# A change to a kernel

A Trainium2 kernel in raw Bass. Each change is traced through the code before it is run; then its result is given, and at the end why.

## The inputs

From the reference program:

~~~python
D_MODEL = 1024
BATCH = 1
SEQ = 256
DEPTH = 2
N_MIXERS = 2
DN_HEADS = 8
DN_HEAD_DIM = 128
DN_DIM = DN_HEADS * DN_HEAD_DIM
DN_CONV = 4
DN_CHUNK = 64
DN_IN = 4 * DN_DIM + 2 * DN_HEADS
MB_HEADS = 8
MB_HEAD_DIM = D_MODEL // MB_HEADS
MB_DIM = MB_HEADS * MB_HEAD_DIM
MB_BLOCK = 256
MB_TOPK = 3
MB_QCHUNK = 16
D_FF = 4 * D_MODEL
RMS_EPS = 1e-6
N_DN_LAYERS = (DEPTH + 1) // 2
N_MB_LAYERS = DEPTH // 2
DEPTH_2 = 1
CHUNK = 64
Q_BLOCK = 128
MEM_LEN = 256
HEAD_DIM = 64
BR_W = 512
N_BRANCH = 4
A_HEADS = BR_W // (2 * HEAD_DIM)
F_HEADS = BR_W // HEAD_DIM
CONV_W = BR_W
CONV_K = 31
SC_W = BR_W
SC_K = 3
IN_COLS = 3 * BR_W + (3 * BR_W + F_HEADS) + 2 * CONV_W + 3 * SC_W
X_HEADS = 4
X_HEAD_DIM = 128
X_W = X_HEADS * X_HEAD_DIM
D_FF_2 = 2816
FFN_K = 3
EPS = 1e-6
_drawn_inputs = setup_inputs
def setup_inputs(seed=0):
    out = dict(first_inputs(seed))
    for name, value in second_inputs(seed + 1).items():
        if name != "x":
            out[name + "_2"] = value
    return out
def setup_inputs(seed=0):
    import zlib
    import numpy as np
    out = dict(_drawn_inputs(seed))
    spreads = {}
    factors = {'dn_out_norm_g': 3.51,
     'b_fgt_2': 33.992,
     'lam_q1_2': 7.963,
     'lam_k1_2': 5.698,
     'lam_k2_2': 5.034,
     'diff_norm_2': 2.888,
     'b_glu_2': 8.0,
     'conv_dw_b_2': 4.078,
     'conv_ln_g_2': 2.929,
     'conv_ln_b_2': 8.0,
     'b_gate_2': 8.0,
     'ffn_dw_b_2': 3.634,
     'mlp_norm_g': 2.805}
    for name, (base, spread) in spreads.items():
        noise = np.random.default_rng([zlib.crc32(name.encode()), seed]).standard_normal(out[name].shape)
        drawn = base * np.exp(spread * noise) if base else spread * noise
        out[name] = __import__('jax').numpy.asarray(drawn.astype(out[name].dtype))
    for name, factor in factors.items():
        out[name] = (out[name] * factor).astype(out[name].dtype)
    return out
~~~

## The kernel

This version passes the check below. Parts that the changes do not touch are left out, as marked.

~~~python
from contextlib import ExitStack
import concourse.bass as bass
from concourse import mybir
F32 = mybir.dt.float32
F32R = mybir.dt.float32r
I32 = mybir.dt.int32
ALU = mybir.AluOpType
ACT = mybir.ActivationFunctionType
AX = mybir.AxisListType.X
P = 128
T = 256
NT = T // P
D = 1024
KT = D // P
# ... lines 15 to 19 left out
EPS = 1e-6
class Mark:
    def __init__(self, sem, value, step=0):
        self.sem, self.value, self.step = sem, value, step
# ... lines 24 to 26 left out
class Signal:
    def __init__(self, sem):
        self.sem, self.count = sem, 0
    def next(self):
        self.count += 1
        return Mark(self.sem, self.count)
    def many(self, n):
        return [self.next() for _ in range(n)]
    def loop(self, iterations, n):
        out = [Mark(self.sem, self.count + k + 1, n) for k in range(n)]
        self.count += n * iterations
        return out
class Use:
    def __init__(self, bank, n, step=0):
        self.bank, self.n, self.step, self.ps = bank, n, step, bank.ps
        self.filled, self.freed = bank.filled, bank.freed
# ... lines 43 to 47 left out
        self.ps, self.filled, self.freed, self.count = ps, filled, freed, 0
    def use(self):
        self.count += 1
        return Use(self, self.count - 1)
# ... lines 52 to 57 left out
        self.sem, self.n = sem, 0
# ... lines 59 to 61 left out
class Part:
    def __init__(self, pe=None, act=None, dve=None, pool=None, acc=None, ready=None, parts=None,
                 uba=None, uss=None, squares=None, on_d=None, y=None, pe_cum=None, dve_cum=None,
                 uc=None, last=None, pe_turn=None, act_copy=None):
        self.pe, self.act, self.dve, self.pool = pe, act, dve, pool
        self.acc, self.ready, self.parts = acc, ready, parts
        self.uba, self.uss, self.squares, self.on_d, self.y = uba, uss, squares, on_d, y
        self.pe_cum, self.dve_cum, self.uc, self.last = pe_cum, dve_cum, uc, last
        self.pe_turn, self.act_copy = pe_turn, act_copy
class Block:
    def __init__(self, U, use=None, dst=None, tokens=False, scale=1.0, uses=None):
        self.U, self.use, self.dst, self.tokens, self.scale, self.uses = U, use, dst, tokens, scale, uses
# ... lines 74 to 86 left out
        self.exp, self.turned, self.squares, self.y_hi = exp, turned, squares, y_hi
        self.max, self.normalise, self.scaled, self.y_lo = max, normalise, scaled, y_lo
        self.root = root
def build(nc, A, out):
    ctx = ExitStack()
    with ctx:
        def sb(name, shape, dt=F32, c=ctx):
            return c.enter_context(nc.sbuf_tensor(name, shape, dt))
        def sem(name):
            return ctx.enter_context(nc.semaphore(name))
# ... lines 97 to 99 left out
        xhi = sb("xhi", [P, KT, T], F32R)
        xlo = sb("xlo", [P, KT, T], F32R)
# ... lines 102 to 108 left out
        ones = sb("ones", [P, P])
        nones = sb("nones", [P, P])
        upper = sb("upper", [P, P])
# ... lines 112 to 116 left out
        sm = sb("sm", [P, 256])
# ... lines 118 to 126 left out
        for b in range(8):
            ps = ctx.enter_context(nc.psum_tensor(f"bank{b}", [P, 512], F32))
            banks.append(Bank(ps, sem(f"filled{b}"), sem(f"freed{b}")))
        G, O = banks[:4], banks[4:]
# ... lines 131 to 141 left out
        norm_kinds = [[Signal(sem(f"{kind}_{what}")) for what in ("sums", "means", "roots")]
# ... lines 143 to 182 left out
        def load(sp, U, src, n=0, i=0):
# ... lines 184 to 190 left out
        def split_hi(act, U, n=0, i=0):
            V = U + AHEAD
            if not n and V >= total_units:
                return
            s = V % RING
            r = V % RAW
            act.wait_ge(raw_in[r], 16 * (V // RAW + 1) + (16 * (n // RAW) * i if n else 0))
            if V >= RING:
                act.wait_ge(unit_begun, at_unit(V - RING + 2, n, i))
            nc.scalar.activation(whi[:, s, :], raw[:, r, :], ACT.Copy).then_inc(hi_ready, 1)
        def split_lo(dve, U, n=0, i=0):
            V = U + AHEAD
            if not n and V >= total_units:
                return
            s = V % RING
            dve.wait_ge(hi_ready, at_unit(V + 1, n, i))
            nc.vector.tensor_tensor(wlo[:, s, :], raw[:, V % RAW, :], f32(whi[:, s, :]),
                                    ALU.subtract).then_inc(lo_ready, 1)
# ... lines 209 to 222 left out
        def narrow_copy(act, use, n):
            act.wait_ge(use.filled, use.n + 1)
            nc.scalar.activation(head_rows[0:n, 0:T], use.ps[0:n, 0:T], ACT.Copy).then_inc(use.freed, 1)
# ... lines 226 to 234 left out
        def gemm_features(pe, U, use, ahi, alo, n=0, i=0, kts=KT, wk0=0, begins=True, norm=None):
            s = U % RING
            pe.wait_ge(lo_ready, at_unit(U + 1, n, i))
            if use.n:
                pe.wait_ge(use.freed, use.at(i))
            wh, wl = wview(whi, s, KT), wview(wlo, s, KT)
            order = [(f, k) for f in range(2) for k in range(kts)]
            if norm:
                order = [(f, k) for half in range(2) for f in range(2) for k in range(4 * half, 4 * half + 4)]
            for f, k in order:
                if norm and f == 0 and k % 4 == 0:
                    for use_ in (norm.parts[k // 4], norm.parts[2 + k // 4]):
                        pe.wait_ge(use_.freed, use_.n + 1)
                fs = slice(f * P, (f + 1) * P)
                ins = mm3(pe, use.ps[:, f * T:(f + 1) * T], wh[:, wk0 + k, fs], wl[:, wk0 + k, fs],
                          ahi[:, k, :], alo[:, k, :], f == 0 and k == 0,
                          f == 1 and k == kts - 1, begins and f == 0 and k == 0)
            ins.then_inc(use.filled, 1)
        def features_part(pe, U, use, ahi, alo, first, last):
            s = U % RING
            if first == 0:
                pe.wait_ge(lo_ready, U + 1)
                if use.n:
                    pe.wait_ge(use.freed, use.n)
            wh, wl = wview(whi, s, KT), wview(wlo, s, KT)
            for n in range(first, last):
                f, k = n // KT, n % KT
                fs = slice(f * P, (f + 1) * P)
                ins = mm3(pe, use.ps[:, f * T:(f + 1) * T], wh[:, k, fs], wl[:, k, fs], ahi[:, k, :], alo[:, k, :],
                          n == 0, n == 2 * KT - 1, n == 0)
            if last == 2 * KT:
                ins.then_inc(use.filled, 1)
# ... lines 267 to 279 left out
        def gemm_rows(pe, U, uses, ahi, alo, first=False, last=False, n=0, i=0):
# ... lines 281 to 285 left out
            for k, t in order:
                ts = slice(t * P, (t + 1) * P)
                for c in range(2):
                    cs = slice(c * 512, (c + 1) * 512)
# ... lines 290 to 297 left out
        def gemm_rows_by_tile(pe, Us, uses, operands, ready, first=False, between=None):
            for t in range(NT):
                ts = slice(t * P, (t + 1) * P)
                for n, U in enumerate(Us):
# ... lines 302 to 308 left out
                    for k in range(2):
                        for c in range(2):
                            cs = slice(c * 512, (c + 1) * 512)
# ... lines 312 to 324 left out
        mhalf = sb("mhalf", [P, 32])
# ... lines 326 to 414 left out
        def transposed_norm(src, g_ap, src_ready, dst_hi, dst_lo):
# ... lines 416 to 450 left out
            def act_part(act, q):
                act.wait_ge(uses[q].filled, uses[q].n + 1)
                nc.scalar.activation(part(dst_hi, q), ps4(q), ACT.Copy).then_inc(hi[q].sem, 1)
# ... lines 454 to 469 left out
        def add_rows(uses):
            def dve_tile(dve, t):
                for c in range(2):
                    use = uses[2 * t + c]
                    dve.wait_ge(use.filled, use.n + 1)
                    hs = h[:, t, c * 512:(c + 1) * 512]
                    nc.vector.tensor_tensor(hs, use.ps[:, :], hs, ALU.add).then_inc(use.freed, 1)
# ... lines 477 to 550 left out
        def dve_hand_over(dve, add, norm, last, kv=None):
# ... lines 552 to 671 left out
        HN = 8
        qkv = extra[:, 96:96 + 6144].rearrange("p (f t) -> p f t", f=24)
        zt = common[:, 0:2048].rearrange("p (f t) -> p f t", f=8)
        sq = common[:, 2048:6144].rearrange("p (f t) -> p f t", f=16)
# ... lines 676 to 695 left out
        beta, gg, gcum, egc = (sm[:, 32 + 16 * j:48 + 16 * j].rearrange("p (t n) -> p t n", t=2) for j in range(4))
        rsq = sm[:, 96:128]
        rq, rk = (rsq[:, 16 * j:16 * j + 16].rearrange("p (t n) -> p t n", t=2) for j in range(2))
        tmp = [sm[:, 128 + 16 * j:144 + 16 * j].rearrange("p (t n) -> p t n", t=2) for j in range(5)]
        nbk, nbek, kdec = (sm[:, 208 + 16 * j:224 + 16 * j].rearrange("p (t n) -> p t n", t=2) for j in range(3))
        sso, fo = (smo[:, 16 * j:16 * j + 16].rearrange("p (t n) -> p t n", t=2) for j in range(2))
        msn = smo[:, 32:64]
        def deltanet_in(norm):
            W = A["dn_w_in"][0]
# ... lines 705 to 721 stand in the diff
                        narrow_product(pe, una)
                    elif u == 2:
                        narrow_turn(pe, una, uba, 16)
# ... lines 725 to 746 stand in the diff
                                                     ACT.Silu).then_inc(silus[u].sem, 1)
            def act_square(act, u):
                act.wait_ge(silus[u].sem, silus[u].value)
                s2 = slice(2 * u, 2 * u + 2)
                nc.scalar.activation(sq[:, s2, :], qkv[:, s2, :], ACT.Square).then_inc(squares[u].sem, 1)
            def act_in(act):
                for u in range(12):
                    split_hi(act, units[u])
# ... lines 755 to 776 left out
                    if u >= 8:
# ... lines 778 to 780 left out
                        for hd in range(4):
                            n = 4 * (c // 2) + hd
# ... lines 783 to 789 stand in the diff
            def dve_scalars(dve, u):
                if u == 3:
                    dve.wait_ge(uba.filled, uba.n + 1)
                    nc.vector.tensor_copy(sm[:, 0:32], uba.ps[:, 0:32]).then_inc(uba.freed, 1)
                    dve.wait_ge(uba.freed, uba.n + 1)
                    link(dve, nc.vector.tensor_tensor(tmp[1], ba[:, :, 8:16], bc3(dtb, 2), ALU.add))
                    link(dve, nc.vector.tensor_scalar(tmp[2], tmp[1], -1.0, None, ALU.mult))
                    link(dve, nc.vector.tensor_tensor(tmp[2], tmp[2], tmp[1], ALU.max))
                    nc.vector.tensor_scalar(tmp[1], tmp[1], 0.0, None, ALU.max).then_inc(z_d.sem, 1)
                elif u == 5:
# ... lines 800 to 806 left out
                    link(dve, nc.vector.tensor_tensor(tmp[2], tmp[2], tmp[0], ALU.subtract))
                    link(dve, nc.vector.tensor_tensor(tmp[1], tmp[1], tmp[2], ALU.add))
                elif u == 7:
                    dve.wait_ge(l1.sem, l1.value)
                    link(dve, nc.vector.tensor_tensor(tmp[1], tmp[1], tmp[4], ALU.add))
                    dve.wait_ge(al.sem, al.value)
                    link(dve, nc.vector.tensor_tensor(tmp[1], tmp[1], bc3(alog, 2), ALU.mult))
# ... lines 814 to 827 stand in the diff
                    dve.wait_ge(first_tap[u].sem, first_tap[u].value)
                    for j in (2, 1, 0):
                        for f in range(2):
# ... lines 831 to 838 left out
                                ins.then_inc(uses[u].freed, 1)
                            else:
# ... lines 841 to 849 stand in the diff
            act.wait_ge(b.use.filled, b.use.n + 1)
# ... lines 851 to 878 stand in the diff
            z_silu = Signal(sem("dn_z_silu")).next()
            o_ss, o_ms, o_rt = (Signal(sem(n_)).many(2) for n_ in ("dn_o_squares", "dn_o_means", "dn_o_roots"))
            on_d = [Signal(sem(f"dn_on{g}")).many(2) for g in range(2)]
            y_hi, y_lo = ([Signal(sem(f"dn_y_{w}{g}")).many(2) for g in range(2)] for w in ("hi", "lo"))
            q_d = Signal(sem("dn_qs")).many(2)
# ... lines 884 to 896 left out
            def four(pe, use, lhs, rhs):
                free(pe, use)
                for hd in range(4):
                    ins = pe.matmul(blk(use, hd), lhs(hd), rhs(hd), start=(hd == 0), stop=(hd == 3),
                                    skip_group_check=True)
# ... lines 902 to 907 left out
            def pe_z(pe, j, a, b):
                features_part(pe, z[j].U, z[j].use, xhi, xlo, a, b)
            def pe_decays(pe, c):
# ... lines 911 to 919 stand in the diff
                free(pe, uRB[c])
                pe.matmul(uRB[c].ps[:, :], ones[:, :], flat(dgb[c]), start=True, stop=True).then_inc(uRB[c].filled, 1)
            def pe_turn_first(pe, c):
                pe.wait_ge(b_done[c].sem, b_done[c].value)
                turn_four(pe, uT[c], lambda hd: xt[c][:, hd, :])
# ... lines 925 to 950 stand in the diff
                    for c in range(4):
                        use = lv[s - 1][c][2] if s else uT[c]
# ... lines 953 to 961 left out
            def pe_output(pe):
# ... lines 963 to 991 left out
                for g in range(2):
                    pe_z(pe, 3, 10 * g, 10 + 6 * g)
                    for pr in range(2):
                        pe.wait_ge(on_d[g][pr].sem, on_d[g][pr].value)
# ... lines 996 to 1000 left out
                        ins.then_inc(uY[g][pr].filled, 1)
# ... lines 1002 to 1005 left out
            def act_exp(act, c):
                act.wait_ge(uD[c].filled, uD[c].n + 1)
                if c >= 2:
                    act.wait_ge(uG[c - 2].freed, uG[c - 2].n + 1)
                nc.scalar.activation(flat(dk[c % 2]), uD[c].ps[:, :], ACT.Exp).then_inc(uD[c].freed, 1)
            def act_keys(act, c):
                g, t = CH[c]
                act.wait_ge(nbk_d.sem, nbk_d.value)
                for hd in range(4):
                    n = 4 * g + hd
                    ins = nc.scalar.activation(dgb[c][:, hd, :], ident[:, :], ACT.Copy, scale=nbk[:, t, n:n + 1])
                ins.then_inc(keys_spread[c].sem, 1)
            def act_ident(act, c):
                act.wait_ge(uG[c].freed, uG[c].n + 1)
                nc.scalar.activation(xt[c], bc3(ident[:, :], 4), ACT.Copy).then_inc(ident_in[c].sem, 1)
            def act_turned(act, c, use):
                act.wait_ge(use.filled, use.n + 1)
# ... lines 1023 to 1030 stand in the diff
                act_exp(act, 2)
# ... lines 1032 to 1046 stand in the diff
                    for c in range(4):
                        use = lv[s][c][0]
                        act.wait_ge(use.filled, use.n + 1)
                        nc.scalar.activation(flat(yb[c]), use.ps[:, :], ACT.Copy).then_inc(use.freed, 1)
                    if s < 2:
                        split_hi(act, z[s].U)
                    elif s == 2:
# ... lines 1054 to 1059 stand in the diff
            def act_copy(act, dst, use):
                act.wait_ge(use.filled, use.n + 1)
                nc.scalar.activation(flat(dst), use.ps[:, :], ACT.Copy).then_inc(use.freed, 1)
            def act_output_squares(act, g, t):
                for hd in range(4):
                    n = 4 * g + hd
                    ins = nc.scalar.activation(trash[g][t][:, hd, :], on[g][t][:, hd, :], ACT.Square,
                                               scale=rq[:, t, n:n + 1], accum_out=sso[:, t, n:n + 1])
# ... lines 1068 to 1073 stand in the diff
                        n = 4 * g + hd
                        ins = nc.scalar.activation(kd[g][:, hd, :], blk(uK[g], hd), ACT.Copy,
                                                   scale=kdec[:, 0, n:n + 1])
                    ins.then_inc(uK[g].freed, 1)
                for g in range(2):
                    act_copy(act, uu[g][0], uU0[g])
                for g in range(2):
                    act_copy(act, st[g], uS[g])
                    act_copy(act, on[g][0], uO0[g])
                act.wait_ge(uO0[0].freed, uO0[0].n + 1)
                act_output_squares(act, 0, 0)
                for g in range(2):
# ... lines 1086 to 1102 stand in the diff
                act_levels(act)
                act_output(act)
            parts = [[(hhi[:, pr], hlo[:, pr]) for pr in range(2)],
                     [(xhi[:, 2 * pr:2 * pr + 2, :], xlo[:, 2 * pr:2 * pr + 2, :]) for pr in range(2)]]
            def ytmp(g, pr):
                return yt[g][:, 512 * pr:512 * pr + 512].rearrange("p (f t) -> p f t", f=2)
            def link(dve, ins):
# ... lines 1110 to 1117 stand in the diff
                dve.wait_ge(egc_a.sem, egc_a.value)
                nc.vector.tensor_tensor(nbek, nbk, egc, ALU.mult).then_inc(dve_self.sem, dve_self.add(1))
            def dve_matrices(dve, c):
                g, t = CH[c]
                dve.wait_ge(uD[c].freed, uD[c].n + 1)
                for hd in range(4):
                    n = 4 * g + hd
                    nc.vector.scalar_tensor_tensor(dk[c % 2][:, hd, :], dk[c % 2][:, hd, :], rk[:, t, n:n + 1], upper[:, :],
# ... lines 1126 to 1133 left out
            def dve_first(dve, c):
                dve.wait_ge(uG[c].freed, uG[c].n + 1)
                dve.wait_ge(uRB[c].filled, uRB[c].n + 1)
                nc.vector.tensor_tensor(flat(bm[c]), uRB[c].ps[:, :], flat(bm[c]), ALU.mult)\
                    .then_inc(uRB[c].freed, 1)
                dve.wait_ge(uRB[c].freed, uRB[c].n + 1)
                dve.wait_ge(ident_in[c].sem, ident_in[c].value)
                nc.vector.copy_predicated(xt[c], bc3(levels[:, 0, :].bitcast(I32), 4), bm[c]).then_inc(b_done[c].sem, 1)
            def dve_setup(dve):
                dve_scales(dve)
# ... lines 1144 to 1157 stand in the diff
                        use = lv[s][c][1]
                        dve.wait_ge(use.filled, use.n + 1)
                        nc.vector.copy_predicated(xt[c], bc3(levels[:, s + 1, :].bitcast(I32), 4),
                                                  use.ps[:, :].rearrange("p (h n) -> p h n", h=4)).then_inc(use.freed, 1)
                    if s < 2:
                        split_lo(dve, z[s].U)
# ... lines 1164 to 1169 left out
            def dve_output(dve):
# ... lines 1171 to 1173 left out
                for g in range(2):
# ... lines 1175 to 1181 left out
                    dve.wait_ge(uQS[g].filled, uQS[g].n + 1)
                    for hd in range(4):
# ... lines 1184 to 1190 stand in the diff
                    nc.vector.tensor_tensor(flat(on[g][1]), uO1[g].ps[:, :], flat(qs[g]), ALU.add)\
                        .then_inc(uO1[g].freed, 1)
                for g in range(2):
                    hs = slice(4 * g, 4 * g + 4)
# ... lines 1195 to 1200 stand in the diff
                        for e in range(2):
                            for t in range(NT):
                                hd = 2 * pr + e
# ... lines 1204 to 1220 stand in the diff
                split_lo(dve, z[3].U)
            def dve_f(dve):
# ... lines 1223 to 1225 left out
            def pool_first(pool):
                pool.wait_ge(una.freed, una.n + 1)
                for c in range(2):
                    nc.gpsimd.tensor_copy(xt[c], bc3(ident[:, :], 4)).then_inc(ident_in[c].sem, 1)
            def pool_f(pool):
                for g in range(2):
                    hs = slice(4 * g, 4 * g + 4)
                    pool.wait_ge(o_ms[g].sem, o_ms[g].value)
                    nc.gpsimd.tensor_tensor(fo[:, :, hs], fo[:, :, hs], mhalf[:, 0:8].rearrange("p (t n) -> p t n", t=2),
                                            ALU.pow).then_inc(o_rt[g].sem, 1)
            return Part(pe=pe_f, act=act_f, dve=dve_f, pool=pool_f, on_d=on_d[0], y=y_lo, parts=parts[0] + parts[1],
                        pe_turn=pool_first)
# ... lines 1238 to 1274 left out
        def block_copy(act, b):
            act.wait_ge(b.use.filled, b.use.n + 1)
            nc.scalar.activation(b.dst, b.use.ps[:, :], ACT.Copy, scale=b.scale).then_inc(b.use.freed, 1)
# ... lines 1278 to 1286 left out
        def attend(e, q_use, k_use, v_use, q, k, v, n_lane, kind, slopes=None, ydst=None,
# ... lines 1288 to 1339 left out
            def act_exp(act):
                for g_, group in enumerate(lane_groups):
                    act.wait_ge(m_neg[g_].sem, m_neg[g_].value)
                    for x in group:
                        for t, (a_, b_) in enumerate(segs):
                            src = us[x].ps[:, a_:b_] if full else buf[x][:, a_:b_]
                            c = 2 * x + t
                            ins = nc.scalar.activation(buf[x][:, a_:b_], src, ACT.Exp, bias=mcol[:, c:c + 1],
                                                       scale=scale, accum_out=scol[:, c:c + 1])
                            if full and t == 1:
                                ins.then_inc(us[x].freed, 1)
                    if not full:
                        ins.then_inc(e_done[g_].sem, 1)
# ... lines 1353 to 1382 left out
            def pe_turn(pe):
                for x in t_lanes:
                    pe.wait_ge(p_done[x // per].sem, p_done[x // per].value)
                    if ut[x].n:
                        pe.wait_ge(ut[x].freed, ut[x].n)
                    for _, _, a_, b_ in blocks:
                        ins = pe.transpose(ut[x].ps[:, b_:b_ + P], buf[x][:, a_:a_ + P], ident[:, :])
                    ins.then_inc(ut[x].filled, 1)
            def act_turn(act):
                for x in t_lanes:
                    act.wait_ge(ut[x].filled, ut[x].n + 1)
                    nc.scalar.activation(buf[x], ut[x].ps[:, 0:W_], ACT.Copy).then_inc(ut[x].freed, 1)
            def pe_values(pe):
                if v_use:
                    pe.wait_ge(v_use.freed, v_use.n + 1)
                for n, x in enumerate(t_lanes):
                    pe.wait_ge(ut[x].freed, ut[x].n + 1)
                    if kind == "diff":
# ... lines 1401 to 1403 left out
                        pe.matmul(u.ps[:, 0:P], buf[x][:, 0:P], v(n, 0), start=True, stop=True,
                                  skip_group_check=True)
                        pe.matmul(u.ps[:, P:2 * P], buf[x][:, P:2 * P], v(n, 0), start=True, stop=False,
                                  skip_group_check=True)
                        pe.matmul(u.ps[:, P:2 * P], buf[x][:, 2 * P:3 * P], v(n, 1), start=False,
                                         stop=True, skip_group_check=True).then_inc(u.filled, 1)
                        continue
                    if kind == "half":
                        u, pr = uv[x // 2], slice(64 * (x % 2), 64 * (x % 2) + 64)
# ... lines 1413 to 1427 left out
                    pe.matmul(o[:, 0:256], v(x, 0), buf[x][:, 0:256], start=True, stop=False,
                              skip_group_check=True)
                    if full:
                        ins = pe.matmul(o[:, 0:256], v(x, 1), buf[x][:, 256:512], start=False, stop=True,
                                        skip_group_check=True)
                    else:
                        ins = pe.matmul(o[:, P:2 * P], v(x, 1), buf[x][:, 256:384], start=False, stop=True,
                                        skip_group_check=True)
# ... lines 1436 to 1438 left out
            if kind != "diff":
                def act_y(act):
                    for n, u in enumerate(uv):
                        act.wait_ge(u.filled, u.n + 1)
                        nc.scalar.activation(ydst(0, n), u.ps[:, 0:w], ACT.Copy).then_inc(y_hi[n].sem, 1)
# ... lines 1444 to 1463 left out
            def pool_rt(pool):
# ... lines 1465 to 1468 left out
                nc.gpsimd.tensor_tensor(ra, msa, mhalf[:, 0:4], ALU.pow).then_inc(o_rt.sem, 1)
# ... lines 1470 to 1487 left out
            def act_y2(act):
                act.wait_ge(uy.filled, uy.n + 1)
                nc.scalar.activation(ydst(0, 0), uy.ps[:, :], ACT.Copy, scale=diff_g8).then_inc(y_hi[0].sem, 1)
                nc.scalar.activation(mx[:, 44:45], ra[:, 0:1], ACT.Copy).then_inc(y_hi[1].sem, 1)
            def dve_y2(dve):
                dve.wait_ge(y_hi[1].sem, y_hi[1].value)
                nc.vector.scalar_tensor_tensor(ydst(1, 0), uy.ps[:, :], diff_g8, f32(ydst(0, 0)),
                                                       ALU.mult, ALU.subtract).then_inc(uy.freed, 1)
# ... lines 1496 to 1578 left out
        def forget_gates(norm):
            un, ug, uc = O[0].use(), O[0].use(), O[1].use()
# ... lines 1581 to 1589 left out
            def pe_turn(pe):
                narrow_turn(pe, un, ug, 8)
            def act_copy(act):
                narrow_copy(act, un, 8)
            def pe_cum(pe):
                pe.wait_ge(f_d.sem, f_d.value)
                if uc.n:
                    pe.wait_ge(uc.freed, uc.n)
                pe.matmul(uc.ps[:, 0:8], upper[:, :], lf[:, 0:8], start=True, stop=True, skip_group_check=True)
                pe.matmul(uc.ps[:, 8:16], ones[:, :], lf[:, 0:8], start=True, stop=False, skip_group_check=True)
                pe.matmul(uc.ps[:, 8:16], upper[:, :], lf[:, 8:16], start=False, stop=True,
                                  skip_group_check=True).then_inc(uc.filled, 1)
# ... lines 1602 to 1608 left out
            def dve_f(dve):
                def link(ins):
                    ins.then_inc(dve_self.sem, dve_self.add(1))
                    dve.wait_ge(dve_self.sem, dve_self.n)
                pair = lam_in.rearrange("p (a b n) -> p a b n", a=2, b=2)
# ... lines 1614 to 1635 left out
                nc.vector.tensor_tensor(lf, lt[0], lt[3], ALU.subtract).then_inc(f_d.sem, 1)
            def dve_cum(dve):
                dve.wait_ge(uc.filled, uc.n + 1)
                nc.vector.tensor_copy(c_col, uc.ps[:, 0:16]).then_inc(uc.freed, 1)
            return Part(pe=pe_f, act=act_f, dve=dve_f, pe_cum=pe_cum, dve_cum=dve_cum, uc=uc, pe_turn=pe_turn,
                        act_copy=act_copy)
        def block2(norm, gates0):
# ... lines 1643 to 1665 left out
            ys_d, ys_h, ys_lo = (Signal(sem(n_)).next() for n_ in ("short_f32", "short_hi", "short_lo"))
# ... lines 1667 to 1697 left out
            def dve_short_lo(dve):
                dve.wait_ge(ys_h.sem, ys_h.value)
                nc.vector.tensor_tensor(blo[:, 12:16, :].rearrange("p f t -> p (f t)"), sbb,
                                        f32(bhi[:, 12:16, :].rearrange("p f t -> p (f t)")),
                                        ALU.subtract).then_inc(ys_lo.sem, 1)
# ... lines 1703 to 1733 left out
            u_ready = Signal(sem("conv_u_ready")).many(2)
# ... lines 1735 to 1748 left out
            diag_done = Signal(sem("diag_done")).many(2)
            def dve_diag(dve, m):
                dve.wait_ge(gates0.uc.freed, gates0.uc.n + 1)
# ... lines 1752 to 1815 left out
            r_p = Signal(sem("conv_root")).next()
            r_d, n_d, s_a, y_lo = (Signal(sem(n_)).next()
                                   for n_ in ("conv_root_diag", "conv_normed", "conv_hi", "conv_lo"))
            sqv = conv_u.rearrange("p f t -> p (f t)")[:, 0:1024].rearrange("p (f t) -> p f t", f=4)
            roots = sqv[:, 0, :]
# ... lines 1821 to 2539 left out
~~~

## The check

Each version is built for the chip and then run in the instruction-level simulator with its race detector on. The run must end, and the outputs must be finite and agree with the reference within bounds. A version can fail by a data race, a semaphore race, a deadlock, NaN or inf, wrong values, a read of memory that it has not written, or a refusal by the build. The simulator fills memory that was never written with NaN and refuses most reads of bytes that still belong to an earlier tile.

## Change 1, to the kernel above

~~~diff
--- before.py
+++ after.py
@@ -705,17 +705,32 @@
             units = [unit(features(W, 256 * u)) for u in range(12)]
             uses = [G[u % 4].use() for u in range(12)]
             una, uba = O[0].use(), O[0].use()
-            uss, ugc, ugl = O[1].use(), O[2].use(), O[3].use()
+            ugc = O[2].use()
+            uss = {x: O[3].use() for x in (1, 0)}
             first_tap, silus = a2d.many(12), Signal(sem("dn_silu")).many(12)
             squares = Signal(sem("dn_square")).many(8)
             al, e1, e2, l1 = Signal(sem("dn_scalar_act")).many(4)
             z_d, u_d, g_d = Signal(sem("dn_scalar_dve")).many(3)
-            roots = Signal(sem("dn_root")).next()
+            roots = dict(zip((1, 0), Signal(sem("dn_root")).many(2)))
             gates_spread = Signal(sem("dn_gates_spread")).many(4)
+            def pe_square_sum(pe, x, n):
+                if n == 0 and uss[x].n:
+                    pe.wait_ge(uss[x].freed, uss[x].n)
+                t, hd = n // HN, n % HN
+                return pe.matmul(uss[x].ps[:, n:n + 1], sq[:, 8 * x + hd, t * P:(t + 1) * P], ones[:, 0:1],
+                                 start=(n == 0), stop=(n == 15), skip_group_check=True)
             def pe_in(pe):
                 wait_parts(pe, norm)
                 for u in range(12):
-                    gemm_features(pe, units[u], uses[u], xhi, xlo)
+                    if u == 10:
+                        for n in range(16):
+                            features_part(pe, units[u], uses[u], xhi, xlo, n, n + 1)
+                            if n == 0:
+                                pe.wait_ge(squares[7].sem, squares[7].value)
+                            ins = pe_square_sum(pe, 1, n)
+                        ins.then_inc(uss[1].filled, 1)
+                    else:
+                        gemm_features(pe, units[u], uses[u], xhi, xlo)
                     if u == 0:
                         constants.pe(pe)
                         pe.wait_ge(sm_lo.sem, sm_lo.value)
@@ -725,22 +740,14 @@
                     elif u == 8:
                         pe.wait_ge(tables_built, 1)
                         pe.wait_ge(g_d.sem, g_d.value)
-                        pe.matmul(ugc.ps[:, 0:16], upper[:, :], sm[:, 48:64], start=True, stop=True)\
-                            .then_inc(ugc.filled, 1)
-                        if ugl.n:
-                            pe.wait_ge(ugl.freed, ugl.n)
-                        pe.matmul(ugl.ps[:, 0:8], ones[:, :], sm[:, 48:56], start=True, stop=True)\
-                            .then_inc(ugl.filled, 1)
-                    elif u == 9:
-                        pe.wait_ge(squares[7].sem, squares[7].value)
-                        for x in range(2):
-                            for t in range(NT):
-                                for hd in range(HN):
-                                    c = 16 * x + 8 * t + hd
-                                    ins = pe.matmul(uss.ps[:, c:c + 1], sq[:, 8 * x + hd, t * P:(t + 1) * P],
-                                                    ones[:, 0:1], start=(c == 0), stop=(c == 31),
-                                                    skip_group_check=True)
-                        ins.then_inc(uss.filled, 1)
+                        pe.matmul(ugc.ps[:, 0:16], upper[:, :], sm[:, 48:64], start=True, stop=True,
+                                  skip_group_check=True)
+                        pe.matmul(ugc.ps[:, 16:24], ones[:, :], sm[:, 48:56], start=False, stop=True,
+                                  skip_group_check=True).then_inc(ugc.filled, 1)
+            def pe_query_sums(pe):
+                for n in range(16):
+                    ins = pe_square_sum(pe, 0, n)
+                ins.then_inc(uss[0].filled, 1)
             def finish_unit(act, u):
                 act.wait_ge(uses[u].freed, uses[u].n + 1)
                 nc.scalar.activation(qkv[:, 2 * u:2 * u + 2, :], qkv[:, 2 * u:2 * u + 2, :],
@@ -783,7 +790,6 @@
                             ins = nc.scalar.activation(dgu[c][:, hd, :], upper[:, :], ACT.Copy,
                                                        scale=gg[:, c % 2, n:n + 1])
                         ins.then_inc(gates_spread[c].sem, 1)
-                finish_unit(act, 11)
             def link(dve, ins):
                 ins.then_inc(dve_self.sem, dve_self.add(1))
                 dve.wait_ge(dve_self.sem, dve_self.n)
@@ -814,14 +820,15 @@
                     nc.vector.tensor_scalar(gg, tmp[1], -1.0, None, ALU.mult).then_inc(g_d.sem, 1)
                 elif u == 9:
                     dve.wait_ge(ugc.filled, ugc.n + 1)
-                    nc.vector.tensor_copy(gcum, ugc.ps[:, 0:16].rearrange("p (t n) -> p t n", t=2)).then_inc(ugc.freed, 1)
-                    dve.wait_ge(ugc.freed, ugc.n + 1)
-                    dve.wait_ge(ugl.filled, ugl.n + 1)
-                    nc.vector.tensor_tensor(kdec[:, 0, :], ugl.ps[:, 0:8], gcum[:, 0, :], ALU.subtract)\
-                        .then_inc(ugl.freed, 1)
+                    link(dve, nc.vector.tensor_copy(gcum, ugc.ps[:, 0:16].rearrange("p (t n) -> p t n", t=2)))
+                    nc.vector.tensor_tensor(kdec[:, 0, :], ugc.ps[:, 16:24], gcum[:, 0, :], ALU.subtract)\
+                        .then_inc(ugc.freed, 1)
                 elif u == 10:
-                    dve.wait_ge(uss.filled, uss.n + 1)
-                    nc.vector.tensor_scalar(msn, uss.ps[:, 0:32], EPS, None, ALU.add).then_inc(uss.freed, 1)
+                    dve_square_means(dve, 1)
+            def dve_square_means(dve, x):
+                dve.wait_ge(uss[x].filled, uss[x].n + 1)
+                nc.vector.tensor_scalar(msn[:, 16 * x:16 * x + 16], uss[x].ps[:, 0:16], EPS, None, ALU.add)\
+                    .then_inc(uss[x].freed, 1)
             def dve_in(dve):
                 for u in range(12):
                     split_lo(dve, units[u])
@@ -841,9 +848,13 @@
                                 ins.then_inc(dve_self.sem, dve_self.add(1))
                     dve_scalars(dve, u)
             def pool_in(pool):
-                pool.wait_ge(uss.freed, uss.n + 1)
-                nc.gpsimd.tensor_tensor(rsq, msn, mhalf[:, :], ALU.pow).then_inc(roots.sem, 1)
-            return Part(pe=pe_in, act=act_in, dve=dve_in, pool=pool_in, uc=(una, ugc, ugl, roots, gates_spread))
+                for x in (1, 0):
+                    cs = slice(16 * x, 16 * x + 16)
+                    pool.wait_ge(uss[x].freed, uss[x].n + 1)
+                    nc.gpsimd.tensor_tensor(rsq[:, cs], msn[:, cs], mhalf[:, 0:16], ALU.pow).then_inc(roots[x].sem, 1)
+            return Part(pe=pe_in, act=act_in, dve=dve_in, pool=pool_in, uc=(una, ugc, roots, gates_spread),
+                        pe_turn=pe_query_sums, act_copy=lambda act: finish_unit(act, 11),
+                        dve_cum=lambda dve: dve_square_means(dve, 0))
         def z_block(j, bank):
             return block_of(A["dn_w_in"][0], 3 * D + 256 * j, bank)
         def act_z(act, b, j, func):
@@ -851,28 +862,29 @@
             nc.scalar.activation(zt[:, 2 * j:2 * j + 2, :], two(b.use.ps[:, :]), func).then_inc(b.use.freed, 1)
         def deltanet_chains(proj):
             B = G + O
-            una, ugc, ugl, roots, gates_spread = proj.uc
+            una, ugc, roots, gates_spread = proj.uc
             CH = [(c // 2, c % 2) for c in range(4)]
             z = [z_block(0, B[6]), z_block(1, B[7])]
             uD, uRB, uG, uKQ = [], [], [], []
             for c in range(4):
-                a, b, k = B[3 * (c % 2):3 * (c % 2) + 3]
+                a, b, k = (B[0], B[1], B[2]) if c % 2 == 0 else (B[4], B[5], B[3])
                 uD.append(a.use())
-                uRB.append(a.use())
                 uG.append(b.use())
                 uKQ.append(k.use())
-            uT = [B[2 * c].use() for c in range(4)]
+                uRB.append(k.use())
+            uT = [B[n].use() for n in (0, 4, 1, 5)]
             lv = [[(B[2 * c].use(), B[2 * c + 1].use(), B[2 * c].use() if s < 5 else None) for c in range(4)]
                   for s in range(6)]
             uK, uV = [B[0].use(), B[3].use()], [[B[3 * g + 1 + t].use() for t in range(2)] for g in range(2)]
             uU0, uS, uO0 = ([B[3 * g + j].use() for g in range(2)] for j in range(3))
             uKS, uQS, uU1 = ([B[3 * g + j].use() for g in range(2)] for j in range(3))
             uO1 = [B[3 * g].use() for g in range(2)]
-            uY = [[B[3 * g + 1 + pr].use() for pr in range(2)] for g in range(2)]
+            uY = [[B[n].use() for n in pair] for pair in ((1, 2), (0, 3))]
             z += [z_block(2, B[6]), z_block(3, B[7])]
             nbk_d = Signal(sem("dn_nbk")).next()
             egc_a, kl_a = Signal(sem("dn_decay")).many(2)
             kdec_d = Signal(sem("dn_decay_dve")).next()
+            rq_d = Signal(sem("dn_query_roots")).next()
             keys_spread = Signal(sem("dn_keys_spread")).many(4)
             ident_in = Signal(sem("dn_ident_in")).many(4)
             b_done = Signal(sem("dn_b_done")).many(4)
@@ -911,9 +923,11 @@
                 pe.wait_ge(gates_spread[c].sem, gates_spread[c].value)
                 free(pe, uD[c])
                 pe.matmul(uD[c].ps[:, :], lowerk, flat(dgu[c]), start=True, stop=True).then_inc(uD[c].filled, 1)
-            def pe_grams(pe, c):
+            def pe_gram(pe, c):
                 g, t = CH[c]
                 four(pe, uG[c], lambda hd: kt_(g, hd, t), lambda hd: kt_(g, hd, t))
+            def pe_cross(pe, c):
+                g, t = CH[c]
                 four(pe, uKQ[c], lambda hd: kt_(g, hd, t), lambda hd: qt_(g, hd, t))
             def pe_keys(pe, c):
                 pe.wait_ge(keys_spread[c].sem, keys_spread[c].value)
@@ -925,26 +939,32 @@
             def pe_setup(pe):
                 pe_decays(pe, 0)
                 pe_decays(pe, 1)
-                pe_grams(pe, 0)
-                pe_grams(pe, 1)
+                pe_gram(pe, 0)
+                pe_cross(pe, 0)
+                pe_gram(pe, 1)
+                proj.pe_turn(pe)
+                pe_cross(pe, 1)
+                pe_decays(pe, 2)
                 pe_z(pe, 0, 0, 4)
                 pe_keys(pe, 0)
-                pe_z(pe, 0, 4, 8)
+                pe_decays(pe, 3)
+                pe_z(pe, 0, 4, 7)
                 pe_keys(pe, 1)
-                pe_z(pe, 0, 8, 12)
-                pe_decays(pe, 2)
-                pe_grams(pe, 2)
-                pe_z(pe, 0, 12, 16)
-                pe_decays(pe, 3)
-                pe_grams(pe, 3)
-                pe_z(pe, 1, 0, 5)
+                pe_gram(pe, 2)
+                pe_z(pe, 0, 7, 11)
+                pe_turn_first(pe, 0)
+                pe_gram(pe, 3)
+                pe_cross(pe, 2)
+                pe_z(pe, 0, 11, 16)
+                pe_turn_first(pe, 1)
+                pe_cross(pe, 3)
+                pe_z(pe, 1, 0, 3)
                 pe_keys(pe, 2)
-                pe_z(pe, 1, 5, 9)
+                pe_z(pe, 1, 3, 8)
                 pe_keys(pe, 3)
-                pe_turn_first(pe, 0)
-                pe_turn_first(pe, 1)
-                pe_z(pe, 1, 9, 16)
+                pe_z(pe, 1, 8, 12)
                 pe_turn_first(pe, 2)
+                pe_z(pe, 1, 12, 16)
                 pe_turn_first(pe, 3)
             def pe_levels(pe):
                 for s in range(6):
@@ -1023,8 +1043,8 @@
                 nc.scalar.activation(flat(xi[c]), use.ps[:, :], ACT.Copy).then_inc(use.freed, 1)
             def act_setup(act):
                 act_exp(act, 0)
+                act_exp(act, 1)
                 act_keys(act, 0)
-                act_exp(act, 1)
                 act_keys(act, 1)
                 act.wait_ge(ugc.freed, ugc.n + 1)
                 nc.scalar.activation(egc, gcum, ACT.Exp).then_inc(egc_a.sem, 1)
@@ -1032,15 +1052,14 @@
                 act_keys(act, 2)
                 act_exp(act, 3)
                 act_keys(act, 3)
-                act.wait_ge(ugl.freed, ugl.n + 1)
                 nc.scalar.activation(kdec[:, 0, :], kdec[:, 0, :], ACT.Exp).then_inc(kl_a.sem, 1)
+                act_turned(act, 0, uT[0])
+                act_ident(act, 2)
                 act_z(act, z[0], 0, ACT.Copy)
-                act_turned(act, 0, uT[0])
                 act_turned(act, 1, uT[1])
-                act_ident(act, 2)
-                act_z(act, z[1], 1, ACT.Copy)
                 act_ident(act, 3)
                 act_turned(act, 2, uT[2])
+                act_z(act, z[1], 1, ACT.Copy)
                 act_turned(act, 3, uT[3])
             def act_levels(act):
                 for s in range(6):
@@ -1054,6 +1073,7 @@
                         for b in z[0:2]:
                             act.wait_ge(b.use.freed, b.use.n + 1)
                         nc.scalar.activation(zt[:, 0:4, :], zt[:, 0:4, :], ACT.Silu).then_inc(z_silu.sem, 1)
+                        proj.act_copy(act)
                     if s < 5:
                         for c in range(4):
                             act_turned(act, c, lv[s][c][2])
@@ -1068,6 +1088,7 @@
                 return ins
             def act_output(act):
                 act.wait_ge(kdec_d.sem, kdec_d.value)
+                act.wait_ge(rq_d.sem, rq_d.value)
                 for g in range(2):
                     act.wait_ge(uK[g].filled, uK[g].n + 1)
                     for hd in range(4):
@@ -1086,17 +1107,17 @@
                     act_copy(act, uu[g][1], uU1[g])
                 act.wait_ge(uO0[1].freed, uO0[1].n + 1)
                 act_output_squares(act, 1, 0)
-                split_hi(act, z[2].U)
                 for g in range(2):
                     act.wait_ge(uO1[g].freed, uO1[g].n + 1)
                     act_output_squares(act, g, 1).then_inc(o_ss[g].sem, 1)
+                split_hi(act, z[2].U)
                 act_z(act, z[2], 2, ACT.Silu)
                 for g in range(2):
-                    if g:
-                        act_z(act, z[3], 3, ACT.Silu)
                     for pr in range(2):
                         act.wait_ge(uY[g][pr].freed, uY[g][pr].n + 1)
                         nc.scalar.activation(parts[g][pr][0], ytmp(g, pr), ACT.Copy).then_inc(y_hi[g][pr].sem, 1)
+                    if g == 0:
+                        act_z(act, z[3], 3, ACT.Silu)
                 split_hi(act, z[3].U)
             def act_f(act):
                 act_setup(act)
@@ -1110,8 +1131,7 @@
                 ins.then_inc(dve_self.sem, dve_self.add(1))
                 dve.wait_ge(dve_self.sem, dve_self.n)
             def dve_scales(dve):
-                dve.wait_ge(roots.sem, roots.value)
-                link(dve, nc.vector.tensor_scalar(rsq[:, 0:16], rsq[:, 0:16], 128.0 ** -0.5, None, ALU.mult))
+                dve.wait_ge(roots[1].sem, roots[1].value)
                 nc.vector.scalar_tensor_tensor(nbk, beta, -1.0, rk, ALU.mult, ALU.mult).then_inc(nbk_d.sem, 1)
             def dve_decays(dve):
                 dve.wait_ge(nbk_d.sem, nbk_d.value)
@@ -1144,14 +1164,18 @@
                 dve_matrices(dve, 0)
                 dve_matrices(dve, 1)
                 dve_first(dve, 0)
+                proj.dve_cum(dve)
                 dve_first(dve, 1)
-                dve_decays(dve)
                 dve_matrices(dve, 2)
                 dve_matrices(dve, 3)
                 dve_first(dve, 2)
                 dve_first(dve, 3)
+                dve_decays(dve)
                 dve.wait_ge(kl_a.sem, kl_a.value)
                 nc.vector.tensor_tensor(kdec[:, 0, :], kdec[:, 0, :], rk[:, 0, :], ALU.mult).then_inc(kdec_d.sem, 1)
+                dve.wait_ge(roots[0].sem, roots[0].value)
+                nc.vector.tensor_scalar(rsq[:, 0:16], rsq[:, 0:16], 128.0 ** -0.5, None, ALU.mult)\
+                    .then_inc(rq_d.sem, 1)
             def dve_levels(dve):
                 for s in range(6):
                     for c in range(4):
@@ -1184,7 +1208,6 @@
                         n = 4 * g + hd
                         ins = nc.vector.tensor_scalar(qs[g][:, hd, :], blk(uQS[g], hd), egc[:, 1, n:n + 1], None, ALU.mult)
                     ins.then_inc(uQS[g].freed, 1)
-                split_lo(dve, z[2].U)
                 for g in range(2):
                     dve.wait_ge(uQS[g].freed, uQS[g].n + 1)
                     dve.wait_ge(uO1[g].filled, uO1[g].n + 1)
@@ -1195,6 +1218,9 @@
                     dve.wait_ge(o_ss[g].sem, o_ss[g].value)
                     nc.vector.tensor_scalar(fo[:, :, hs], sso[:, :, hs], 1.0 / 128, EPS, ALU.mult, ALU.add)\
                         .then_inc(o_ms[g].sem, 1)
+                split_lo(dve, z[2].U)
+                for g in range(2):
+                    hs = slice(4 * g, 4 * g + 4)
                     dve.wait_ge(o_rt[g].sem, o_rt[g].value)
                     link(dve, nc.vector.tensor_tensor(fo[:, :, hs], fo[:, :, hs], rq[:, :, hs], ALU.mult))
                     for pr in range(2):
@@ -1204,17 +1230,21 @@
                                 ins = nc.vector.tensor_scalar(on[g][t][:, hd, :], on[g][t][:, hd, :],
                                                               fo[:, t, 4 * g + hd:4 * g + hd + 1], None, ALU.mult)
                         ins.then_inc(on_d[g][pr].sem, 1)
-                for g in range(2):
-                    if g == 0:
-                        dve.wait_ge(z_silu.sem, z_silu.value)
-                    else:
-                        for b in z[2:4]:
-                            dve.wait_ge(b.use.freed, b.use.n + 1)
-                    for pr in range(2):
+                pairs_ = [(g, pr) for g in range(2) for pr in range(2)]
+                for n in range(5):
+                    if n < 4:
+                        g, pr = pairs_[n]
+                        if n == 0:
+                            dve.wait_ge(z_silu.sem, z_silu.value)
+                        elif n == 2:
+                            for b in z[2:4]:
+                                dve.wait_ge(b.use.freed, b.use.n + 1)
                         dve.wait_ge(uY[g][pr].filled, uY[g][pr].n + 1)
                         h2 = slice(4 * g + 2 * pr, 4 * g + 2 * pr + 2)
                         nc.vector.scalar_tensor_tensor(ytmp(g, pr), two(uY[g][pr].ps[:, :]), dn_gn, zt[:, h2, :],
                                                        ALU.mult, ALU.mult).then_inc(uY[g][pr].freed, 1)
+                    if n:
+                        g, pr = pairs_[n - 1]
                         dve.wait_ge(y_hi[g][pr].sem, y_hi[g][pr].value)
                         nc.vector.tensor_tensor(parts[g][pr][1], ytmp(g, pr), f32(parts[g][pr][0]), ALU.subtract)\
                             .then_inc(y_lo[g][pr].sem, 1)
~~~

### Trace

1. The diff, hunk by hunk.
- Input projection: `ugl` and its O[3] use go. `ugc` keeps O[2]. `uss` becomes two uses of O[3], key 1 then key 0, and `roots` becomes two marks. Unit 10 runs by `features_part` with the key sums interleaved. The query sums move to `pe_query_sums`. The `ones` product lands in `ugc` columns 16:24.
- `finish_unit(act, 11)` leaves `act_in` and becomes `act_copy`.
- `dve_scalars` is reworked for u 9 and 10; `pool_in` has two passes; the Part gains three callbacks.
- Chains: new banks for `uD`, `uRB`, `uG`, `uKQ`, `uT`, `uY`; new `rq_d`; grams are split and PE setup reordered.
- ACT and DVE orders change in setup, levels and output; the query root scale moves to the end of `dve_setup`.

2. Unit 10. Trips n=0..15 call `features_part(..., n, n + 1)`. First trip: waits for `lo_ready` and `use.freed`, with start true. Middle trip n=8: f=1, k=0, start false, as in `gemm_features`. Last trip: `last == 16` increments `filled` once. `unit_begun` is requested only at n=0, as before. `squares[7]` is waited for after n=0, and comes from ACT work on unit 7, which does not need unit 10. Unit 10 is in G[2] and the sums are in O[3], so no clear in one bank touches the other.

3. Does a single start suffice for sixteen columns? n=0 clears the bank's bits; n=1..15 write separate columns whose bits are clear, so each overwrites. The Trainium skill's page on PSUM gives this rule. DVE reads 0:16, all written. The query pass starts at n=0 after `pe.wait_ge(uss[0].freed, uss[0].n)`, which is the freeing by `dve_square_means(dve, 1)`. That call is in `dve_in` at u=10, ahead of anything from the chains. The bank is safe.

4. `ugc`: the first product starts and writes 0:16. The second has start false on 16:24, where the bits were just cleared, so it overwrites. PE matmuls complete in program order, so one `filled` covers both. DVE copies `gcum` through `link`, so the same-engine read in the next subtraction is ordered. Shapes are [P,8] against [P,8]. `ugc.freed` comes after `kdec`; ACT waits for it before `egc` and, later in its order, the `kdec` exponent. The removed `ugl` waits have no remaining reader.

5. Roots. x=1 covers `rsq[:,16:32]`, which is `rk`, from `msn[:,16:32]`, from `sq[:, 8+hd]`, the keys. x=0 covers `rq`. `dve_scales` waits for `roots[1]` and reads only `rk` and `beta`. The scale of `rq` waits for `roots[0]` and increments `rq_d`, awaited by `act_output` before `scale=rq`. The DVE read `fo * rq` follows `o_ss`, raised by ACT after `rq_d`. Lines 1126-1133 are left out, so another reader of `rq` cannot be ruled out there; the printed output path applies `rq` itself.

6. Can Pool block? `pool_in` now waits for `uss[0].freed`. DVE gives that after `dve_first(dve, 0)`, which waits for `ident_in[0]` from `pool_first`. If `pool_in` were issued before `pool_first`, this would be a cycle. The caller is left out. `pool_first` is a separate callback from `pool_f` and begins with `pool.wait_ge(una.freed, una.n + 1)`, an event of the first units; that wait would be idle after the old `pool_in`. The printed shape points to `pool_first` running first, so no cycle is shown, but this stays a risk.

7. Banks in setup, PE issue order against use order.
- B0: uD0, uD2, uT0. B4: uD1, uD3, uT1. B1: uG0, uG2, uT2. B5: uG1, uG3, uT3.
- B2: cross0, keys0, cross2, keys2. B3: cross1, keys1, cross3, keys3.
All agree with the creation order `uKQ` then `uRB`. B6 passes from `ugc` to z[0], B7 from `uss[0]` to z[1], both freed by DVE.

8. Deadlock walk. PE: decays 0 and 1, gram0, cross0, gram1, query sums (need `uss[1]` freed), cross1 (needs unit 11 freed in `dve_in`). decays2 needs exp0. keys0 needs `uKQ[0]` freed by matrices 0. decays3 needs exp1, now ahead of keys0 on ACT. DVE first(0) gets keys0; first(1) gets keys1. `turn_first(0)` needs `b_done[0]` and uD2 freed by exp2, whose `uG[0].freed` is present. cross2 needs uRB0 freed by first(0); cross3 needs uRB1 freed by first(1). Matrices 2 and 3 then proceed. `act_ident(2)` follows `act_turned(0)`, both available, and first(2) gets its ident. ident(3) follows z[0] and turned(1); z[0] finishes after cross2, turned(1) needs `b_done[1]`. first(3) follows, then turns 2 and 3. No cycle.

9. `finish_unit(11)` now runs in `act_levels` beside the `z_silu` work. Unit 11 holds value features 22 and 23. `uV` follows all `lv` uses of B1, B2, B4, B5, whose level-5 frees on even banks come from ACT after this Silu. ACT is strict FIFO. The exact PE lines are left out; the bank chain orders them if they use `free`.

10. Does `sq[:, 0:8]`, now live until the query sums, meet an earlier write? Before those sums ACT may write `dk[0]`, `dk[1]`, `dgb[0]` and `dgb[1]`, and DVE `dk` and `bm[0]`, among others. Their placement is in lines 676-695, left out. This is undecided.
`act_turned(0)` and `act_ident(2)` also run before keys 2 and 3 finish; whether `xi` or `xt` share bytes with `dgb` is left out too.

11. Output. `split_hi(z[2])` moves after the second squares, and DVE `split_lo(z[2])` after both `o_ms`. ACT's squares need only `uO1` freed, already issued by DVE, so no cycle. Does z[3] want that split? z[1] needed its own weights in setup with only splits through unit 11 done, so AHEAD is at least 2, and the split at z[1] covers z[3].

12. Final pairs. n=0: uY[0][0]. n=1: uY[0][1], then y_hi[0][0]. n=2 waits for z[3] freed; ACT reaches it after y_hi[0][1], whose uY[0][1] was freed at n=1. n=4 drains the last pair. `xhi` is overwritten only for g=1, after z[3] was consumed. uY[1] in B0 and B3 follows `uO1[0]` and `uO1[1]`, freed before `on_d[1]`.

13. No fault follows from the printed lines. The riskiest new access is the late read of `sq[:, 0:8]` by the query sums; its producer is ordered by the `squares[7]` wait, while its later overwriters are unseen. The tightest wait is Pool's on `uss[0].freed`, met if `pool_first` is issued early, as its own `una.freed` wait indicates. The forecast is a pass, with a race by shared bytes next, then a Pool deadlock.

Verdict before the run: it passes the check (chance of passing: 75 in 100).

### Result

The version passed the check.

## Why change 1 passed

A near version deadlocked:

~~~text
DeadlockException: Deadlock detected!
simulate(): machine quiescent with 22 timeline(s) still parked — deadlock:
  core 0 I-107: parked on SemWait { wait: SyncWait { sync_type: semaphore, id: 119, ant_name: Some("lo_ready"), wait_mode: sem_ge_imm, wait_value: Some(16), wait_reg: None }, receive_overhead_ns: 0 }
  core 0 I-12192: parked on SemWait { wait: SyncWait { sync_type: semaphore, id: 115, ant_name: Some("freed7"), wait_mode: sem_ge_imm, wait_value: Some(3), wait_reg: None }, receive_overhead_ns: 35 }
[cut]
~~~

From that version to this one:

~~~diff
--- before.py
+++ after.py
@@ -712,5 +712,5 @@
             al, e1, e2, l1 = Signal(sem("dn_scalar_act")).many(4)
             z_d, u_d, g_d = Signal(sem("dn_scalar_dve")).many(3)
-            roots = Signal(sem("dn_root")).many(2)
+            roots = dict(zip((1, 0), Signal(sem("dn_root")).many(2)))
             gates_spread = Signal(sem("dn_gates_spread")).many(4)
             def pe_square_sum(pe, x, n):
~~~

The version passes because the two root marks are numbered in the order Pool raises them. `roots = dict(zip((1, 0), Signal(sem("dn_root")).many(2)))` gives `roots[1]` value 1 and `roots[0]` value 2, and `pool_in` runs `for x in (1, 0)`. `dve_scales` waits for `roots[1].value`, so Pool's first increment releases it. Only later does `proj.dve_cum(dve)` free the query sums, which Pool's second pass needs.

The near version used plain `.many(2)`, so `roots[1]` had value 2. DVE then needed both Pool increments before it could pass `dve_scales`. Pool's second increment waits for `uss[0].freed`, which DVE gives only in `proj.dve_cum`, after `dve_scales`. That is a cycle.

The wait on `freed7` for 3 is likely Pool's second pass: O[3] is bank 7, and `uss[0].n + 1` is 3 if the bank had one earlier use. The message names neither engine nor line. The `lo_ready` wait for 16 is likely a consequence. The deciding rule comes from the code: `Mark.value` follows creation order, and `wait_ge` tests a count, not which pass raised it. The cycle depends on no simulator rule, so the near version would likely hang a chip too; not run there.

The trace in hindsight. The forecast was right. Step 8, the deadlock walk, decided it, but it began past `dve_scales` and never gave the two root marks their values. Step 5 said "`dve_scales` waits for `roots[1]`" without working out that this is a wait for 1, met by Pool's first pass; that is the line the near version broke. Step 6 found the other half, Pool's wait for `uss[0].freed`, and tied it only to the order of `pool_first`. The pass settles, for the simulator, step 6's doubt about that order and step 10's about shared bytes. Steps 5, 6, 9, 10 leaned on left-out lines.

To carry over. When one semaphore carries several marks and the producer's loop order changes, work out each mark's value in the order it is raised, then check that no waiter needs a later increment that depends on that waiter's own later work.
